# Dense SwiGLU layer computed directly in transposed layout, without the PE transposes of the hidden activations

A Trainium2 kernel in raw Bass, reviewed for correctness before it was run.

## The reference

~~~python
import math
import jax, jax.numpy as jnp
from jax import lax
import numpy as np
D_MODEL = 1024
BATCH = 1
SEQ = 256
DEPTH = 2
N_MIXERS = 2
DIFF_HEAD_DIM = 64
DIFF_HEADS = D_MODEL // (2 * DIFF_HEAD_DIM)
MOBA_HEAD_DIM = 64
MOBA_HEADS = D_MODEL // MOBA_HEAD_DIM
MOBA_BLOCK = 256
MOBA_TOPK = 3
Q_BLOCK = 128
MOBA_Q_CHUNK = 16
D_FF = 2816
N_EXPERTS = 8
TOP_K_EXPERTS = 2
D_EXPERT = 3584
NORM_EPS = 1e-6
SUBLN_EPS = 1e-5
N_DIFF_LAYERS = (DEPTH + 1) // 2
N_MOBA_LAYERS = DEPTH // 2
kernel_name = 'hybrid_diffattn_moba_moe_trunk'
def alibi_slopes(n_heads):
    return jnp.asarray(2.0 ** (-8.0 * np.arange(1, n_heads + 1) / n_heads), dtype=jnp.float32)
def rms_norm(x, g, eps=NORM_EPS):
    x32 = x.astype(jnp.float32)
    y = x32 * lax.rsqrt(jnp.mean(x32 * x32, axis=-1, keepdims=True) + eps)
    return (y * g.astype(jnp.float32)).astype(x.dtype)
def swiglu(u, w_gate, w_up, w_down):
    return (jax.nn.silu(u @ w_gate) * (u @ w_up)) @ w_down
def diff_attention(h, w_qkv, w_o, lam, subln, layer_idx):
    B, S, _ = h.shape
    H, d = DIFF_HEADS, DIFF_HEAD_DIM
    q, k, v = jnp.split(h @ w_qkv, 3, axis=-1)
    q = q.reshape(B, S, H, 2, d).transpose(0, 2, 3, 1, 4)
    k = k.reshape(B, S, H, 2, d).transpose(0, 2, 3, 1, 4)
    v = v.reshape(B, S, H, 2 * d).transpose(0, 2, 1, 3)
    lam_init = 0.8 - 0.6 * math.exp(-0.3 * layer_idx)
    l32 = lam.astype(jnp.float32)
    lam_full = jnp.exp(jnp.sum(l32[0] * l32[1])) - jnp.exp(jnp.sum(l32[2] * l32[3])) + lam_init
    slopes = alibi_slopes(H)
    key_pos = jnp.arange(S)
    scale = d ** -0.5
    def query_block(start):
        qb = lax.dynamic_slice_in_dim(q, start, Q_BLOCK, axis=3)
        s = jnp.einsum('bhiqd,bhikd->bhiqk', qb, k).astype(jnp.float32) * scale
        dist = (start + jnp.arange(Q_BLOCK))[:, None] - key_pos[None, :]
        bias = -slopes[:, None, None] * dist.astype(jnp.float32)
        s = jnp.where(dist >= 0, s + bias[None, :, None], -jnp.inf)
        p = jax.nn.softmax(s, axis=-1)
        a = p[:, :, 0] - lam_full * p[:, :, 1]
        return jnp.einsum('bhqk,bhkd->bhqd', a.astype(v.dtype), v)
    o = lax.map(query_block, jnp.arange(0, S, Q_BLOCK))
    o = o.transpose(1, 0, 3, 2, 4).reshape(B, S, H, 2 * d)
    o = rms_norm(o, subln, SUBLN_EPS) * (1.0 - lam_init)
    return o.reshape(B, S, H * 2 * d) @ w_o
def moba_attention(h, w_qkv, w_o):
    B, S, _ = h.shape
    H, d, BLK = MOBA_HEADS, MOBA_HEAD_DIM, MOBA_BLOCK
    q, k, v = jnp.split(h @ w_qkv, 3, axis=-1)
    q = q.reshape(B, S, H, d).transpose(0, 2, 1, 3)
    k = k.reshape(B, S, H, d).transpose(0, 2, 1, 3)
    v = v.reshape(B, S, H, d).transpose(0, 2, 1, 3)
    NB = -(-S // BLK)
    pad = NB * BLK - S
    k_blocks = jnp.pad(k, ((0, 0), (0, 0), (0, pad), (0, 0))).reshape(B, H, NB, BLK, d)
    v_blocks = jnp.pad(v, ((0, 0), (0, 0), (0, pad), (0, 0))).reshape(B, H, NB, BLK, d)
    k_mean = jnp.mean(k_blocks, axis=3)
    k_eff = min(MOBA_TOPK, NB)
    b_idx = jnp.arange(B)[:, None, None, None]
    h_idx = jnp.arange(H)[None, :, None, None]
    slopes = alibi_slopes(H)
    scale = d ** -0.5
    def query_chunk(start):
        qc = lax.dynamic_slice_in_dim(q, start, MOBA_Q_CHUNK, axis=2)
        t = start + jnp.arange(MOBA_Q_CHUNK)
        own = start // BLK
        gate = jnp.einsum('bhqd,bhnd->bhqn', qc, k_mean).astype(jnp.float32)
        gate = jnp.where(jnp.arange(NB) < own, gate, -jnp.inf)
        _, sel = lax.top_k(gate, k_eff)
        valid = jnp.arange(k_eff) < own
        k_sel = k_blocks[b_idx, h_idx, sel]
        v_sel = v_blocks[b_idx, h_idx, sel]
        s_sel = jnp.einsum('bhqd,bhqjsd->bhqjs', qc, k_sel).astype(jnp.float32) * scale
        pos_sel = sel[..., None] * BLK + jnp.arange(BLK)
        dist_sel = (t[:, None, None] - pos_sel).astype(jnp.float32)
        s_sel = jnp.where(valid[:, None], s_sel - slopes[None, :, None, None, None] * dist_sel, -jnp.inf)
        k_own = lax.dynamic_index_in_dim(k_blocks, own, axis=2, keepdims=False)
        v_own = lax.dynamic_index_in_dim(v_blocks, own, axis=2, keepdims=False)
        s_own = jnp.einsum('bhqd,bhsd->bhqs', qc, k_own).astype(jnp.float32) * scale
        dist_own = t[:, None] - (own * BLK + jnp.arange(BLK))[None, :]
        s_own = jnp.where(dist_own >= 0,
                          s_own - slopes[None, :, None, None] * dist_own.astype(jnp.float32),
                          -jnp.inf)
        scores = jnp.concatenate([s_sel.reshape(B, H, MOBA_Q_CHUNK, k_eff * BLK), s_own], axis=-1)
        p = jax.nn.softmax(scores, axis=-1).astype(v.dtype)
        p_sel = p[..., :k_eff * BLK].reshape(B, H, MOBA_Q_CHUNK, k_eff, BLK)
        p_own = p[..., k_eff * BLK:]
        return (jnp.einsum('bhqjs,bhqjsd->bhqd', p_sel, v_sel)
                + jnp.einsum('bhqs,bhsd->bhqd', p_own, v_own))
    o = lax.map(query_chunk, jnp.arange(0, S, MOBA_Q_CHUNK))
    o = o.transpose(1, 0, 3, 2, 4).reshape(B, S, H * d)
    return o @ w_o
def moe_swiglu(h, router, w_gate, w_up, w_down):
    B, S, D = h.shape
    tok = h.reshape(B * S, D)
    logits = (tok @ router).astype(jnp.float32)
    top_v, top_i = lax.top_k(logits, TOP_K_EXPERTS)
    w = jax.nn.softmax(top_v, axis=-1)
    gates = jnp.sum(jax.nn.one_hot(top_i, N_EXPERTS, dtype=jnp.float32) * w[..., None], axis=1)
    out = jnp.zeros_like(tok)
    for e in range(N_EXPERTS):
        out = out + gates[:, e:e + 1].astype(tok.dtype) * swiglu(tok, w_gate[e], w_up[e], w_down[e])
    return out.reshape(B, S, D)
def setup_inputs(seed: int = 0) -> dict:
    key = jax.random.key(seed)
    ks = jax.random.split(key, 18)
    D = D_MODEL
    nrm = jax.random.normal
    return {
        'x': nrm(ks[0], (BATCH, SEQ, D), jnp.float32),
        'norm_mix': 1.0 + 0.02 * nrm(ks[1], (DEPTH, D), jnp.float32),
        'norm_ffn': 1.0 + 0.02 * nrm(ks[2], (DEPTH, D), jnp.float32),
        'diff_w_qkv': nrm(ks[3], (N_DIFF_LAYERS, D, 3 * D), jnp.float32) * D ** -0.5,
        'diff_w_o': nrm(ks[4], (N_DIFF_LAYERS, D, D), jnp.float32) * D ** -0.5,
        'diff_lambda': 0.1 * nrm(ks[5], (N_DIFF_LAYERS, 4, DIFF_HEAD_DIM), jnp.float32),
        'diff_subln': 1.0 + 0.02 * nrm(ks[6], (N_DIFF_LAYERS, 2 * DIFF_HEAD_DIM), jnp.float32),
        'moba_w_qkv': nrm(ks[7], (N_MOBA_LAYERS, D, 3 * D), jnp.float32) * D ** -0.5,
        'moba_w_o': nrm(ks[8], (N_MOBA_LAYERS, D, D), jnp.float32) * D ** -0.5,
        'ffn_w_gate': nrm(ks[9], (N_DIFF_LAYERS, D, D_FF), jnp.float32) * D ** -0.5,
        'ffn_w_up': nrm(ks[10], (N_DIFF_LAYERS, D, D_FF), jnp.float32) * D ** -0.5,
        'ffn_w_down': nrm(ks[11], (N_DIFF_LAYERS, D_FF, D), jnp.float32) * D_FF ** -0.5,
        'moe_router': nrm(ks[12], (N_MOBA_LAYERS, D, N_EXPERTS), jnp.float32) * D ** -0.5,
        'moe_w_gate': nrm(ks[13], (N_MOBA_LAYERS, N_EXPERTS, D, D_EXPERT), jnp.float32) * D ** -0.5,
        'moe_w_up': nrm(ks[14], (N_MOBA_LAYERS, N_EXPERTS, D, D_EXPERT), jnp.float32) * D ** -0.5,
        'moe_w_down': nrm(ks[15], (N_MOBA_LAYERS, N_EXPERTS, D_EXPERT, D), jnp.float32) * D_EXPERT ** -0.5,
        'final_norm': 1.0 + 0.02 * nrm(ks[16], (D,), jnp.float32),
    }
def reference(x, norm_mix, norm_ffn, diff_w_qkv, diff_w_o, diff_lambda, diff_subln,
              moba_w_qkv, moba_w_o, ffn_w_gate, ffn_w_up, ffn_w_down,
              moe_router, moe_w_gate, moe_w_up, moe_w_down, final_norm):
    h = x
    for i in range(DEPTH):
        j = i // N_MIXERS
        u = rms_norm(h, norm_mix[i])
        if i % N_MIXERS == 0:
            mix = diff_attention(u, diff_w_qkv[j], diff_w_o[j], diff_lambda[j], diff_subln[j], i)
        else:
            mix = moba_attention(u, moba_w_qkv[j], moba_w_o[j])
        h = h + mix
        u = rms_norm(h, norm_ffn[i])
        if i % 2 == 0:
            ffn = swiglu(u, ffn_w_gate[j], ffn_w_up[j], ffn_w_down[j])
        else:
            ffn = moe_swiglu(u, moe_router[j], moe_w_gate[j], moe_w_up[j], moe_w_down[j])
        h = h + ffn
    return rms_norm(h, final_norm)
_drawn_inputs = setup_inputs
def setup_inputs(seed=0):
    import zlib
    import numpy as np
    out = dict(_drawn_inputs(seed))
    spreads = {}
    factors = {}
    for name, (base, spread) in spreads.items():
        noise = np.random.default_rng([zlib.crc32(name.encode()), seed]).standard_normal(out[name].shape)
        drawn = base * np.exp(spread * noise) if base else spread * noise
        out[name] = __import__('jax').numpy.asarray(drawn.astype(out[name].dtype))
    for name, factor in factors.items():
        out[name] = (out[name] * factor).astype(out[name].dtype)
    return out
~~~

## The kernel before

This version passed the check below.

Parts that the change does not touch are left out, as marked.

~~~python
import math
from contextlib import ExitStack
import numpy as np
import concourse.bass as bass
from concourse import mybir
F32 = mybir.dt.float32
F32R = mybir.dt.float32r
I32 = mybir.dt.int32
U32 = mybir.dt.uint32
ALU = mybir.AluOpType
ACT = mybir.ActivationFunctionType
AX = mybir.AxisListType
P = 128
GROUP = 512
RING = 7
HL = 6
AHEAD = 5
GS = 8
SLOT = GS * GROUP
POOL_EVERY = 4
POOL_GS = GS // POOL_EVERY
BIG = 1e30
def trunk(nc, x, norm_mix, norm_ffn, diff_w_qkv, diff_w_o, diff_lambda, diff_subln, moba_w_qkv, moba_w_o,
          ffn_w_gate, ffn_w_up, ffn_w_down, moe_router, moe_w_gate, moe_w_up, moe_w_down, final_norm, out):
    _, T, D = x.shape
    TB = T // P
    KD = D // P
    FF = ffn_w_gate.shape[2]
    E, DE = moe_w_gate.shape[1], moe_w_gate.shape[3]
    W = 512
    NF = -(-FF // W)
    NE = DE // W
    FBW = W // P
    PAIRS = D // P
    UNITS = PAIRS * TB
    EPS, SUB_EPS, SUB = 1e-6, 1e-5, 1.0 - (0.8 - 0.6 * math.exp(0.0))
    LAM_INIT = 0.8 - 0.6 * math.exp(0.0)
    SCALE = 64 ** -0.5
# ... lines 39 to 67 left out
    NS = len(slots)
    first_group = [sum(g for _, g in slots[:s]) for s in range(NS + 1)]
    NG = first_group[NS]
    STEPS = UNITS + 2
    FILL = ([5, 3, 4, 3, 3, 3, 3, 3, 3, 2, 0, 0, 0, 1, 1, 1, 0, 0], [5, 3, 4, 3, 3, 3, 3, 3, 3, 2, 0, 0, 0, 1, 1, 1, 1, 1])
    LATE = 2
    HALF_BUILD = 12
# ... lines 75 to 89 left out
    IS = len(item_slots)
    IG = GS * IS
    assert IS % RING == 0 and IG % HL == 0 and all(g == GS for _, g in slots[-RING:])
    with ExitStack() as ctx:
        def sb(name, shape, dt=F32, stack=ctx):
            return stack.enter_context(nc.sbuf_tensor(name, shape, dt))
        def sem(name):
            return ctx.enter_context(nc.semaphore(name))
# ... lines 98 to 122 left out
        head_rstd = sb("head_rstd", [P, TB, PAIRS])
        attn = ExitStack()
        qT = sb("qT", [P, PAIRS, T], F32, attn)
        kT = sb("kT", [P, PAIRS, T], F32, attn)
        val = sb("val", [P, TB, D], F32, attn)
        probs = sb("probs", [P, 2, 2, T], F32, attn)
        lam = probs[:, 0, 0, :].rearrange("p (a d) -> p a d", a=4)
        lam_prod = probs[:, 0, 1, 0:64]
        junk = sb("junk", [P, P], F32, attn)
        probsT = sb("probsT", [P, 2, 4, P], F32, attn)
        dist = sb("dist", [P, 3 * P], F32, attn)
        attn.close()
        hid = sb("hid", [P, TB, W])
        gain = hid[:, :, :].rearrange("p b n -> p (b n)")
        hhi = sb("hhi", [P, FBW, T], F32R)
        hlo = sb("hlo", [P, FBW, T], F32R)
        ihi = sb("ihi", [P, KD, P], F32R)
        ilo = sb("ilo", [P, KD, P], F32R)
        yhi = sb("yhi", [P, D], F32R)
        ylo = sb("ylo", [P, D], F32R)
        pick = sb("pick", [P, TB, P], F32R)
        pickT = sb("pickT", [P, T], F32R)
        eqA = sb("eqA", [P, TB, P])
        gate_of_slot = sb("gate_of_slot", [P, 1])
        rt_hi = sb("rt_hi", [P, KD, E], F32R)
        rt_lo = sb("rt_lo", [P, KD, E], F32R)
# ... lines 149 to 174 left out
        psA = ctx.enter_context(nc.psum_tensor("psA", [P, 2, W], F32))
        psB = ctx.enter_context(nc.psum_tensor("psB", [P, 2, W], F32))
        psY = ctx.enter_context(nc.psum_tensor("psY", [P, 4, W], F32))
# ... lines 178 to 242 left out
        add_done = sem("add_done")
        m_silu = sem("m_silu")
        m_hid = sem("m_hid")
        m_hidT = sem("m_hidT")
        m_hhi = sem("m_hhi")
        m_hlo = sem("m_hlo")
        out_rows = sem("out_rows")
        stored = sem("stored")
        block = ctx.enter_context(nc.Block())
        def repeat(ap, dim, n):
            layout = [list(d) for d in ap.ap]
            return bass.AP(ap.tensor, ap.offset, layout[:dim] + [[0, n]] + layout[dim:])
        def f(ap):
            return ap.bitcast(F32)
        def ring_group(s, g):
            return ring[:, s % RING, g * GROUP:(g + 1) * GROUP]
        def wait_group(eng, n):
            if by_pool[n]:
                eng.wait_ge(lo_pool, pool_upto[n + 1])
            else:
                eng.wait_ge(lo_dve, dve_upto[n + 1])
        def n_items(eng):
            eng.wait_ge(table_set, 1)
            return eng.value_load(extra[0:1, 0:1], min_val=0, max_val=3) + E
        def slot_landed(i, j):
# ... lines 268 to 278 left out
        BUILDS = [("norm", 0), ("attn", 0), ("norm", 1), ("norm", 2), ("attn", 1), ("norm", 3)]
        ROWS_BEFORE = [0, 2, 4, 6, None, 8]
        GAIN_ROW = (0, 2 * KD, KD, 3 * KD)
        PARTS = [[(half, tb) for half in range(2) for tb in range(TB)]] * 4 + \
                [[(half, tb) for tb in range(TB) for half in range(2)]]
        ROWS_GAINED = 11
# ... lines 285 to 341 left out
        def _(act):
            split = [0]
            def split_to(n):
                for m in range(split[0], min(n, NG)):
# ... lines 346 to 350 left out
                    if m >= HL:
                        act.wait_ge(group_used, m - HL + 1)
                    nc.scalar.copy(whi[:, m % HL, :], ring_group(s, g)).then_inc(hi_done, 1)
                split[0] = max(split[0], min(n, NG))
            def square_sums(norm):
                for part, (half, tb) in enumerate(PARTS[norm]):
# ... lines 357 to 363 left out
                    nc.scalar.activation(rowbuf[:, tb, cs], res[:, tb, cs], ACT.Square, scale=D ** -0.5,
                                         accum_out=ssq[:, norm, half, tb:tb + 1]).then_inc(ssq_done, 1)
            def build(b, first=0, last=KD // 2):
                kind, j = BUILDS[b]
                for q in range(first, last):
# ... lines 369 to 392 left out
            def copy_probT(layer, u):
# ... lines 394 to 396 left out
                if u >= 2:
                    act.wait_ge(pv_done, n - 1)
                nc.scalar.copy(probsT[:, u % 2, 0:blocks, :], psY[:, 2, 0:blocks * P]).then_inc(probT_out, 1)
            def head_square(u):
                pair, tb = u // TB, u % TB
# ... lines 402 to 407 left out
            def copy_out(layer, j):
                half, kind = divmod(j, 3)
                act.wait_ge(group_used, first_group[first_slot["qkv", layer] + j + 1])
                ps = psA if j % 2 == 0 else psB
                if kind == 0:
# ... lines 413 to 423 left out
            for layer in range(2):
# ... lines 425 to 451 left out
                split_to(first_group[first_slot["wo", layer] + 1] - LATE + AHEAD)
                build(3 * layer + 1, 2, 4)
                if layer == 1:
                    act.dma_start(gain, norm_ffn[1].partition_broadcast(P)).then_inc(gain_in, 16)
                split_to(first_group[first_slot["wo", layer] + 2] + AHEAD)
                square_sums(2 * layer + 1)
                if layer == 0:
                    build(2)
                    for c in range(NF):
                        w = width[c]
                        split_to(first_group[gate_slot[c] + 1] + AHEAD)
                        act.wait_ge(group_used, first_group[gate_slot[c] + 1])
                        nc.scalar.activation(hid[:, :, 0:w], psA[:, :, 0:w], ACT.Silu).then_inc(silu_done, 1)
                        last = down_slot[c - 1] if c else up_slot[c]
                        split_to(first_group[last + 1] + AHEAD)
                        for q in range(w // (2 * P)):
                            act.wait_ge(hidT_done, 2 * c + q + 1)
                            nc.scalar.copy(hhi[:, 2 * q:2 * q + 2, :], psB[:, q, :]).then_inc(hhi_done, 1)
                    split_to(first_group[first_slot["qkv", 1]] + AHEAD)
            act.wait_ge(router_in, 16)
            nc.scalar.copy(rt_hi[:, :, :], rt[:, :, :]).then_inc(rt_split, 1)
            nc.scalar.copy(count[:, 0, :], ones[:, :])
            nc.scalar.copy(count[:, 1, :], before[:, :]).then_inc(count_set, 1)
            build(5)
            for tb in range(TB):
                act.wait_ge(rows_done, ROWS_GAINED + tb)
                act.wait_ge(logit_mm, 1)
                if tb == 1:
                    act.wait_ge(wdiff, 1)
                    nc.scalar.activation(wtmp[:, 0, :], wtmp[:, 1, :], ACT.Exp).then_inc(wexp, 1)
                nc.scalar.copy(xhi[:, :, :].rearrange("p k t -> p (k t)")[:, tb * D:(tb + 1) * D],
                               rowbuf[:, tb, :]).then_inc(rowhi_done, 1)
            def item_split(i, first, last):
                for m in range(first, last):
                    j, g = m // GS, m % GS
                    r = (NS + j) % RING
                    if g == 0:
                        act.wait_ge(slot_full[r], slot_landed(i, j))
                    act.wait_ge(group_used, used_at(i, m - HL + 1))
                    nc.scalar.copy(whi[:, (NG + m) % HL, :], ring[:, r, g * GROUP:(g + 1) * GROUP]).then_inc(hi_done, 1)
            def gather_hi(i):
                for q in range(2):
                    act.wait_ge(gather_mm, 2 * i + (q + 1))
                    nc.scalar.copy(ihi[:, 4 * q:4 * q + 4, :], psY[:, 2 + q, :]).then_inc(ihi_done, 1)
            def hidden_hi(i, c):
                act.wait_ge(m_hidT, i * NE + (c + 1))
                nc.scalar.copy(hhi[:, :, 0:P], psB[:, 1, :].rearrange("p (b t) -> p b t", t=P)).then_inc(m_hhi, 1)
            nc.scalar.activation(small[:, 8:9], ones[:, 0:1], ACT.Silu)
            item_split(0, 0, AHEAD)
            gather_hi(0)
            n = n_items(act)
            with act.Fori(0, n) as i:
                done = AHEAD
                for c in range(NE):
                    stop = GS * (item_slot["gate", c] + 1) + AHEAD
                    item_split(i, done, stop)
                    done = stop
                    if c:
                        hidden_hi(i, c - 1)
                    act.wait_ge(group_used, used_at(i, stop - AHEAD))
                    nc.scalar.activation(hid[:, 0, :], psA[:, 0, :], ACT.Silu).then_inc(m_silu, 1)
                stop = GS * item_slot["down", NE - 1] + AHEAD
                item_split(i, done, stop)
                hidden_hi(i, NE - 1)
                gather_hi(i + 1)
                item_split(i, stop, IG)
                item_split(i + 1, 0, AHEAD)
                act.wait_ge(group_used, used_at(i, IG))
                act.wait_ge(pickT_set, 2 * i + 2)
                nc.scalar.activation(yhi[:, :], psY[:, 0:2, :].rearrange("p b n -> p (b n)"), ACT.Copy,
                                     scale=gate_of_slot[:, 0:1]).then_inc(yhi_done, 1)
            act.dma_start(gain, final_norm.partition_broadcast(P)).then_inc(gain_in, 16)
            square_sums(4)
        @block.gpsimd
        def _(pool):
# ... lines 527 to 551 left out
            def halve_to(n):
                for m in range(halved[0], min(n, NG)):
                    if by_pool[m]:
                        s, g = group_of[m]
                        pool.wait_ge(hi_done, m + 1)
                        nc.gpsimd.tensor_tensor(wlo[:, m % HL, :], ring_group(s, g), f(whi[:, m % HL, :]),
                                                ALU.subtract).then_inc(lo_pool, 1)
                halved[0] = max(halved[0], min(n, NG))
            def root(norm):
# ... lines 561 to 586 left out
            for tb in range(TB):
                pool.wait_ge(rowhi_done, tb + 1)
                part = slice(tb * D, (tb + 1) * D)
                nc.gpsimd.tensor_tensor(xlo[:, :, :].rearrange("p k t -> p (k t)")[:, part], rowbuf[:, tb, :],
                                        f(xhi[:, :, :]).rearrange("p k t -> p (k t)")[:, part],
                                        ALU.subtract).then_inc(rowlo_done, 1)
            n = n_items(pool)
            with pool.Fori(0, n) as i:
                for m in range(POOL_EVERY - 1, IG, POOL_EVERY):
                    j, g = m // GS, m % GS
                    pool.wait_ge(hi_done, used_at(i, m + 1))
                    nc.gpsimd.tensor_tensor(wlo[:, (NG + m) % HL, :], ring[:, (NS + j) % RING, g * GROUP:(g + 1) * GROUP],
                                            f(whi[:, (NG + m) % HL, :]), ALU.subtract).then_inc(lo_pool, 1)
            root(4)
        @block.vector
        def _(dve):
# ... lines 603 to 608 left out
            def halve_to(n):
                for m in range(halved[0], min(n, NG)):
                    if not by_pool[m]:
                        s, g = group_of[m]
                        dve.wait_ge(hi_done, m + 1)
                        nc.vector.tensor_tensor(wlo[:, m % HL, :], ring_group(s, g), f(whi[:, m % HL, :]),
                                                ALU.subtract).then_inc(lo_dve, 1)
                halved[0] = max(halved[0], min(n, NG))
            def norm_diag(norm):
                for tb in range(TB):
                    dve.wait_ge(rstd_done, TB * norm + tb + 1)
                    nc.vector.tensor_scalar(rowbuf[:, tb, 0:P], ident[:, :], rstd[:, norm, tb:tb + 1], None,
                                            ALU.mult).then_inc(rows_done, 1)
            def build(b, first=0, last=KD // 2):
                kind, j = BUILDS[b]
                for q in range(first, last):
# ... lines 625 to 653 left out
            def combine(u):
# ... lines 655 to 659 left out
                nc.vector.scalar_tensor_tensor(
                    out=probs[:, u % 2, 0, 0:keys], in0=probs[:, u % 2, 1, 0:keys], scalar=mix[:, u:u + 1],
                    in1=probs[:, u % 2, 0, 0:keys], op0=ALU.mult, op1=ALU.add).then_inc(mixed, 1)
            def invert(u):
                dve.wait_ge(exp_done, UNITS + u + 1)
                nc.vector.reciprocal(prob_inv[:, 1, u, :], prob_sum[:, 1, u, :]).then_inc(mixed, 1)
            def output_rows(layer, u):
# ... lines 667 to 669 left out
                if layer == 0:
                    nc.vector.tensor_scalar(rows_, psY[:, 3, 0:P], prob_inv[:, 0, u, 0:1], None,
                                            ALU.mult).then_inc(o_done, 1)
                else:
                    dve.wait_ge(mixed, UNITS + u + 1)
                    nc.vector.tensor_tensor(rows_.rearrange("p (i d) -> p i d", i=2),
                                            psY[:, 3, 0:P].rearrange("p (i d) -> p i d", i=2),
                                            repeat(prob_inv[:, 1, u, :], 2, 64), ALU.mult).then_inc(o_done, 1)
            def norm_heads(half):
                dve.wait_ge(o_rstd, half + 1)
# ... lines 680 to 684 left out
            def update_residual(end, bank):
                halve_to(end + AHEAD)
                for half in range(2):
                    dve.wait_ge(group_used, end - 1 + half)
                    for tb in range(TB):
                        r = res[:, tb, half * W:(half + 1) * W]
                        nc.vector.tensor_tensor(r, bank(tb, half), r, ALU.add).then_inc(res_done, 1)
            def add_to_residual(tb, ps):
                r = res[:, tb, :]
                return nc.vector.tensor_tensor(r, ps.rearrange("p b n -> p (b n)"), r, ALU.add)
# ... lines 695 to 703 left out
            nc.vector.tensor_scalar(gain_cols[:, 4 * KD:4 * KD + 1], psA[:, 0, 4 * KD:4 * KD + 1], SUB, None,
                                    ALU.mult).then_inc(gains_set, 1)
            for layer in range(2):
                for q in range(KD // 2):
# ... lines 708 to 741 left out
                build(3 * layer + 1, 2, 4)
                end = first_group[first_slot["wo", layer] + 2]
                update_residual(end, lambda tb, half: (psA, psB)[tb][:, half, :])
                if layer == 1:
                    break
                norm_diag(1)
                build(2)
                for c in range(NF):
                    w = width[c]
                    halve_to(first_group[up_slot[c] + 1] + AHEAD)
                    dve.wait_ge(silu_done, c + 1)
                    dve.wait_ge(group_used, first_group[up_slot[c] + 1])
                    nc.vector.tensor_tensor(hid[:, :, 0:w], psB[:, :, 0:w], hid[:, :, 0:w], ALU.mult).then_inc(hid_done, 1)
                    last = down_slot[c - 1] if c else up_slot[c]
                    halve_to(first_group[last + 1] + AHEAD)
                    for q in range(w // (2 * P)):
                        dve.wait_ge(hhi_done, 2 * c + q + 1)
                        nc.vector.tensor_tensor(
                            hlo[:, 2 * q:2 * q + 2, :].rearrange("p k t -> p (k t)"), psB[:, q, :],
                            f(hhi[:, 2 * q:2 * q + 2, :]).rearrange("p k t -> p (k t)"), ALU.subtract).then_inc(hlo_done, 1)
                end = first_group[first_slot["qkv", 1]]
                update_residual(end, lambda tb, half: psY[:, 2 * tb + half, :])
                norm_diag(2)
            dve.wait_ge(rt_split, 1)
            nc.vector.tensor_tensor(rt_lo[:, :, :], rt[:, :, :], f(rt_hi[:, :, :]), ALU.subtract).then_inc(rt_split, 1)
            norm_diag(3)
            build(5)
            nc.vector.tensor_scalar(first_place[:, :], expert_no[:, :], float(P), None, ALU.mult)
            nc.vector.tensor_scalar(jump_base[:, :], expert_no[:, :], -float(P), float(P * (E - 1)), ALU.mult, ALU.add)
            nc.vector.memset(over[:, 0:5], 0.0)
            nc.vector.memset(over2[:, 0:2], 0.0)
            link(nc.vector.memset(over4[:, 0:4], 0.0))
            def expert_rows(tb):
                nc.vector.scalar_tensor_tensor(out=rowbuf[:, tb, :], in0=res[:, tb, :], scalar=rstd[:, 3, tb:tb + 1],
                                               in1=gain, op0=ALU.mult, op1=ALU.mult).then_inc(rows_done, 1)
            dve.wait_ge(gain_in, 16)
            dve.wait_ge(turn_done, 4 * 6)
            expert_rows(0)
            dve.wait_ge(logit_mm, 1)
            nc.vector.tensor_copy(logitT[:, :], psA[0:E, 0, 0:T]).then_inc(logitT_out, 1)
            dve.wait_ge(logit_mm, 2)
            link(nc.vector.tensor_copy(logit[:, :, :], psA[:, 1, 0:TB * E].rearrange("p (b e) -> p b e", e=E)))
# ... lines 784 to 788 left out
            link(ins)
            nc.vector.tensor_tensor(wtmp[:, 1, :], top[:, :, 1], top[:, :, 0], ALU.subtract).then_inc(wdiff, 1)
            link(nc.vector.tensor_copy(top_atf[:, :, :], top_at[:, :, :]))
            link(nc.vector.tensor_tensor(chosen[:, :, :, :], repeat(repeat(expert_no[:, :], 1, TB), 1, 2),
# ... lines 793 to 809 left out
            def one_hots(i):
# ... lines 811 to 821 left out
                dve.wait_ge(pick_set, 3 * i + 3)
            def item_halve(i, first, last):
                for m in range(first, last):
                    if m % POOL_EVERY != POOL_EVERY - 1:
                        dve.wait_ge(hi_done, used_at(i, m + 1))
                        g = m % GS
                        nc.vector.tensor_tensor(
                            wlo[:, (NG + m) % HL, :], ring[:, (NS + m // GS) % RING, g * GROUP:(g + 1) * GROUP],
                            f(whi[:, (NG + m) % HL, :]), ALU.subtract).then_inc(lo_dve, 1)
            def gather_lo(i):
                for q in range(2):
                    dve.wait_ge(ihi_done, 2 * i + (q + 1))
                    nc.vector.tensor_tensor(
                        ilo[:, 4 * q:4 * q + 4, :].rearrange("p k t -> p (k t)"), psY[:, 2 + q, :],
                        f(ihi[:, 4 * q:4 * q + 4, :]).rearrange("p k t -> p (k t)"), ALU.subtract).then_inc(ilo_done, 1)
            def hidden_lo(i, c):
                dve.wait_ge(m_hhi, i * NE + (c + 1))
                nc.vector.tensor_tensor(hlo[:, :, 0:P], psB[:, 1, :].rearrange("p (b t) -> p b t", t=P),
                                        f(hhi[:, :, 0:P]), ALU.subtract).then_inc(m_hlo, 1)
            def add_scattered(i, tb, ps):
                dve.wait_ge(scatter_mm, TB * i + (tb + 1))
                add_to_residual(tb, ps).then_inc(add_done, 1)
            one_hots(0)
            nc.vector.tensor_tensor(extra_f[:, 0:1], over_before[:, E - 1:E], over[:, 4 + E:5 + E], ALU.add)
# ... lines 846 to 854 left out
            link(nc.vector.tensor_tensor(wgt[:, 0, :], first_wgt[:, :], wtmp[:, 0, :], ALU.mult))
            nc.vector.tensor_tensor(wgt[:, 1, :], first_wgt[:, :], wgt[:, 0, :], ALU.subtract).then_inc(wgt_set, 1)
            n = n_items(dve)
            item_halve(0, 0, AHEAD)
            gather_lo(0)
            with dve.Fori(0, n) as i:
                done = AHEAD
                for c in range(NE):
                    stop = GS * (item_slot["gate", c] + 1) + AHEAD
                    item_halve(i, done, stop)
                    if c == 0:
                        add_scattered(i, 0, psY[:, 2:4, :])
                    else:
                        hidden_lo(i, c - 1)
                    done, stop = stop, GS * (item_slot["up", c] + 1) + AHEAD
                    item_halve(i, done, stop)
                    done = stop
                    dve.wait_ge(m_silu, i * NE + (c + 1))
                    dve.wait_ge(group_used, used_at(i, stop - AHEAD))
                    nc.vector.tensor_tensor(hid[:, 0, :], psB[:, 0, :], hid[:, 0, :], ALU.mult).then_inc(m_hid, 1)
                    if c == 0:
                        add_scattered(i, 1, psY[:, 2:4, :])
                    if c == 1:
                        dve.wait_ge(pickT_mm, i + 1)
                        nc.vector.tensor_copy(pickT[:, :], psA[:, 1, 0:T]).then_inc(pickT_set, 1)
                        nc.vector.tensor_copy(gate_of_slot[:, :], psA[:, 1, T:T + 1]).then_inc(pickT_set, 1)
                    if c == 2:
                        one_hots(i + 1)
                stop = GS * item_slot["down", NE - 1] + AHEAD
                item_halve(i, done, stop)
                hidden_lo(i, NE - 1)
                gather_lo(i + 1)
# ... lines 887 to 889 left out
                nc.vector.scalar_tensor_tensor(out=ylo[:, :], in0=psY[:, 0:2, :].rearrange("p b n -> p (b n)"),
                                               scalar=gate_of_slot[:, 0:1], in1=f(yhi[:, :]), op0=ALU.mult,
                                               op1=ALU.subtract).then_inc(ylo_done, 1)
            for tb in range(TB):
                add_scattered(n, tb, psA[:, :, :] if tb else psY[:, 2:4, :])
            dve.wait_ge(gain_in, 32)
            for tb in range(TB):
                dve.wait_ge(rstd_done, TB * 4 + tb + 1)
                nc.vector.scalar_tensor_tensor(out=rowbuf[:, tb, :], in0=res[:, tb, :], scalar=rstd[:, 4, tb:tb + 1],
                                               in1=gain, op0=ALU.mult, op1=ALU.mult).then_inc(out_rows, 1)
        @block.tensor
        def _(pe):
            mm = nc.tensor.matmul
            def three(ps, xh, xl, wh, wl, start, stop, shared=False):
                mm(ps, xh, wh, start=start, stop=False, skip_group_check=shared)
                mm(ps, xh, wl, start=False, stop=False, skip_group_check=shared)
                return mm(ps, xl, wh, start=False, stop=stop, skip_group_check=shared)
            def build(b, first=0, last=KD // 2):
                kind, j = BUILDS[b]
                for q in range(first, last):
# ... lines 910 to 912 left out
                        pe.wait_ge(rows_done, ROWS_BEFORE[b] + q // 2 + 1)
                    for tb in range(TB):
                        if kind == "norm" and q == 0:
                            pe.wait_ge(rows_done, ROWS_BEFORE[b] + tb + 1)
                        for k in range(2):
                            at = turned(b, q)[:, k * T + tb * P:k * T + (tb + 1) * P]
                            chunk = slice((2 * q + k) * P, (2 * q + k + 1) * P)
                            if kind == "norm":
                                ins = mm(at, res[:, tb, chunk], rowbuf[:, tb, 0:P], start=True, stop=True)
                            else:
                                ins = nc.tensor.transpose(at, rowbuf[:, tb, chunk], ident[:, :])
                    ins.then_inc(turn_done, 1)
            def cols_group(s, g, b, ps, w=W):
                n, per = first_group[s] + g, GROUP // w
                wait_group(pe, n)
                for kk in range(per):
                    k = per * g + kk
                    pe.wait_ge(xlo_done, 4 * b + k // 2 + 1)
                    for tb in range(TB):
                        xs = slice(tb * P, (tb + 1) * P)
                        ws = slice(kk * w, (kk + 1) * w)
                        ins = three(ps[:, tb, 0:w], xhi[:, k, xs], xlo[:, k, xs], whi[:, n % HL, ws],
                                    wlo[:, n % HL, ws], k == 0, k == KD - 1)
                ins.then_inc(group_used, 1)
            def cols_slot(s, b, ps, w=W):
                for g in range(slots[s][1]):
                    cols_group(s, g, b, ps, w)
            def turned_group(s, k, b, ps):
                n = first_group[s] + k
                wait_group(pe, n)
                pe.wait_ge(xlo_done, 4 * b + k // 2 + 1)
                for fb in range(4):
                    ws = slice(fb * P, (fb + 1) * P)
                    ins = three(ps[:, fb // 2, (fb % 2) * T:(fb % 2 + 1) * T], whi[:, n % HL, ws],
                                wlo[:, n % HL, ws], xhi[:, k, :], xlo[:, k, :],
                                k == 0 and fb % 2 == 0, k == KD - 1, shared=True)
                ins.then_inc(group_used, 1)
            def qkv_group(layer, j, g):
                if g == 0:
                    if j >= 2:
                        pe.wait_ge(qkv_done, 6 * layer + j - 1)
                    elif layer == 0:
                        pe.wait_ge(gains_set, 1)
                (cols_group if j % 3 == 2 else turned_group)(first_slot["qkv", layer] + j, g, 3 * layer,
                                                             psA if j % 2 == 0 else psB)
            def rows_group(s, g, left, outs, first, last):
                n, (k, half) = first_group[s] + g, divmod(g, 2)
                wait_group(pe, n)
                xh, xl = left(k)
                for tb in range(TB):
                    xs = slice(tb * P, (tb + 1) * P)
                    ins = three(outs[tb][:, half, :], xh[:, xs], xl[:, xs], whi[:, n % HL, :],
                                wlo[:, n % HL, :], first and k == 0, last and g >= slots[s][1] - 2)
                ins.then_inc(group_used, 1)
            def rows_slot(s, left, outs, first, last):
                for g in range(slots[s][1]):
                    rows_group(s, g, left, outs, first, last)
            def wo_group(layer, j, g):
                def attn_left(k):
                    if j == 0 and g == 0:
                        pe.wait_ge(xlo_done, 4 * (3 * layer + 1) + 2)
                    elif j == 1:
                        pe.wait_ge(xlo_done, 4 * (3 * layer + 1) + 2 + k // 2 + 1)
                    return xhi[:, 4 * j + k, :], xlo[:, 4 * j + k, :]
                rows_group(first_slot["wo", layer] + j, g, attn_left, (psA, psB), j == 0, j == 1)
            def fill(layer, first, last):
                for n in range(first, last):
                    s, g = group_of[n]
# ... lines 981 to 1029 left out
            nc.tensor.transpose(psA[:, 0, 0:4 * KD + 1], gain_rows[0:4 * KD + 1, :],
                                ident[0:4 * KD + 1, 0:4 * KD + 1]).then_inc(gains_T, 1)
            for layer in range(2):
                b = 3 * layer
# ... lines 1034 to 1052 left out
                    fill(layer, middle, stop)
                turn = first_group[first_slot["wo", layer] + 1] - LATE
                fill(layer, filled[layer][STEPS], turn)
                build(b + 1, 2, 4)
                fill(layer, turn, first_group[first_slot["wo", layer] + 2])
                if layer == 1:
                    break
                build(2)
                for c in range(NF + 1):
                    if c < NF:
                        if c:
                            pe.wait_ge(silu_done, c)
                        cols_slot(gate_slot[c], 2, psA, width[c])
                        if c:
                            pe.wait_ge(hlo_done, 2 * c)
                        cols_slot(up_slot[c], 2, psB, width[c])
                    if c:
                        def hidden_left(g, c=c):
                            pe.wait_ge(hlo_done, 2 * (c - 1) + g // 2 + 1)
                            return hhi[:, g, :], hlo[:, g, :]
                        rows_slot(down_slot[c - 1], hidden_left, (psY[:, 0:2, :], psY[:, 2:4, :]), c == 1, c == NF)
                    if c < NF:
                        pe.wait_ge(hid_done, c + 1)
                        for q in range(width[c] // (2 * P)):
                            for fb in range(2):
                                for tb in range(TB):
                                    ins = nc.tensor.transpose(
                                        psB[:, q, fb * T + tb * P:fb * T + (tb + 1) * P],
                                        hid[:, tb, (2 * q + fb) * P:(2 * q + fb + 1) * P], ident[:, :])
                            ins.then_inc(hidT_done, 1)
            build(5)
            pe.wait_ge(rt_split, 2)
            for k in range(KD):
                pe.wait_ge(xlo_done, 4 * 5 + k // 2 + 1)
                ins = three(psA[0:E, 0, 0:T], rt_hi[:, k, :], rt_lo[:, k, :], xhi[:, k, :], xlo[:, k, :],
                            k == 0, k == KD - 1)
            ins.then_inc(logit_mm, 1)
            pe.wait_ge(logitT_out, 1)
            for tb in range(TB):
                ins = nc.tensor.transpose(psA[:, 1, tb * E:(tb + 1) * E], logitT[:, tb * P:(tb + 1) * P], ident[0:E, 0:E])
            ins.then_inc(logit_mm, 1)
            pe.wait_ge(count_set, 1)
# ... lines 1095 to 1098 left out
            mm(psA[:, 0, 2 * E:3 * E], count[:, 0, :], member[:, 0, :], start=True, stop=False)
            mm(psA[:, 0, 2 * E:3 * E], count[:, 0, :], member[:, 1, :], start=False, stop=True).then_inc(pos_mm, 1)
            rows_hi = xhi[:, :, :].rearrange("p k t -> p (k t)")
            rows_lo = xlo[:, :, :].rearrange("p k t -> p (k t)")
            def gather(i):
                pe.wait_ge(pick_set, 3 * i + 2)
                for q in range(2):
# ... lines 1106 to 1111 left out
                    ins.then_inc(gather_mm, 1)
            def scatter(i, tb, ps, end=False):
                if tb == 0:
                    pe.wait_ge(ylo_done, i + 1)
                    pe.wait_ge(ilo_done, 2 * i + 2)
                elif not end:
                    pe.wait_ge(add_done, TB * i + tb)
                for half in range(2):
                    ws = slice(half * W, (half + 1) * W)
                    mm(ps[:, half, :], pickT[:, tb * P:(tb + 1) * P], yhi[:, ws], start=True, stop=False)
                    ins = mm(ps[:, half, :], pickT[:, tb * P:(tb + 1) * P], ylo[:, ws], start=False, stop=True)
                ins.then_inc(scatter_mm, 1)
            def hidden_turn(i, c):
                pe.wait_ge(m_hid, i * NE + (c + 1))
                for fb in range(FBW):
                    ins = nc.tensor.transpose(psB[:, 1, fb * P:(fb + 1) * P], hid[:, 0, fb * P:(fb + 1) * P], ident[:, :])
                ins.then_inc(m_hidT, 1)
            def item_slot_products(i, j):
                kind, c = item_slots[j]
                if kind == "gate" and c:
                    pe.wait_ge(m_silu, i * NE + c)
                if kind == "down":
                    pe.wait_ge(m_hlo, i * NE + (c + 1))
                for g in range(GS):
                    m = GS * j + g
                    at = (NG + m) % HL
                    wait_item_group(pe, i, m)
                    if j == 0 and g == GS // 2:
# ... lines 1140 to 1144 left out
                    else:
                        ps = (psA if kind == "gate" else psB)[:, 0, :]
                        ins = three(ps, ihi[:, g, :], ilo[:, g, :], whi[:, at, :], wlo[:, at, :], g == 0, g == KD - 1)
                    ins.then_inc(group_used, 1)
            pe.wait_ge(rowlo_done, TB)
            gather(0)
# ... lines 1151 to 1175 left out
_INS = ["x", "norm_mix", "norm_ffn", "diff_w_qkv", "diff_w_o", "diff_lambda", "diff_subln", "moba_w_qkv", "moba_w_o",
        "ffn_w_gate", "ffn_w_up", "ffn_w_down", "moe_router", "moe_w_gate", "moe_w_up", "moe_w_down", "final_norm"]
def kernel(**inputs):
# ... lines 1179 to 1182 left out
    for name in _INS:
        a = np.ascontiguousarray(inputs[name])
        arrays[f"in_{name}"] = a
        args.append(nc.dram_tensor(f"in_{name}", a.shape, mybir.dt.from_np(a.dtype), kind="ExternalInput").ap())
    args.append(nc.dram_tensor("out", inputs["x"].shape, F32, kind="ExternalOutput").ap())
# ... lines 1188 to 1190 left out
~~~

## The change

The dense feed-forward layer now multiplies with the weights as the stationary operand, so gate and up land in PSUM as [ff, token]. Silu, the product and the hi/lo split then work on one flat SBUF tile `hidT`, already in the layout that the down projection needs. This removes the PE transposes and the use of their semaphore. `psB` is also freed as soon as the product is taken, so the next up projection need not wait for the split. The MoE loop keeps its layout through a `hid` view of the same bytes.

~~~diff
--- before.py
+++ after.py
@@ -131,10 +131,11 @@
         junk = sb("junk", [P, P], F32, attn)
         probsT = sb("probsT", [P, 2, 4, P], F32, attn)
         dist = sb("dist", [P, 3 * P], F32, attn)
         attn.close()
-        hid = sb("hid", [P, TB, W])
-        gain = hid[:, :, :].rearrange("p b n -> p (b n)")
+        hidT = sb("hidT", [P, FBW, T])
+        gain = hidT[:, :, :].rearrange("p b n -> p (b n)")
+        hid = hidT[:, 0:2, :].rearrange("p b n -> p (b n)")
         hhi = sb("hhi", [P, FBW, T], F32R)
         hlo = sb("hlo", [P, FBW, T], F32R)
         ihi = sb("ihi", [P, KD, P], F32R)
         ilo = sb("ilo", [P, KD, P], F32R)
@@ -251,8 +252,10 @@
         block = ctx.enter_context(nc.Block())
         def repeat(ap, dim, n):
             layout = [list(d) for d in ap.ap]
             return bass.AP(ap.tensor, ap.offset, layout[:dim] + [[0, n]] + layout[dim:])
+        def flat(t, w):
+            return t[:, :, :].rearrange("p b n -> p (b n)")[:, 0:w * TB]
         def f(ap):
             return ap.bitcast(F32)
         def ring_group(s, g):
             return ring[:, s % RING, g * GROUP:(g + 1) * GROUP]
@@ -460,14 +463,16 @@
                     for c in range(NF):
                         w = width[c]
                         split_to(first_group[gate_slot[c] + 1] + AHEAD)
                         act.wait_ge(group_used, first_group[gate_slot[c] + 1])
-                        nc.scalar.activation(hid[:, :, 0:w], psA[:, :, 0:w], ACT.Silu).then_inc(silu_done, 1)
+                        nc.scalar.activation(flat(hidT, w), psA.rearrange("p b n -> p (b n)")[:, 0:w * TB],
+                                             ACT.Silu).then_inc(silu_done, 1)
                         last = down_slot[c - 1] if c else up_slot[c]
                         split_to(first_group[last + 1] + AHEAD)
-                        for q in range(w // (2 * P)):
-                            act.wait_ge(hidT_done, 2 * c + q + 1)
-                            nc.scalar.copy(hhi[:, 2 * q:2 * q + 2, :], psB[:, q, :]).then_inc(hhi_done, 1)
+                        act.wait_ge(hid_done, c + 1)
+                        if c:
+                            act.wait_ge(group_used, first_group[last + 1])
+                        nc.scalar.copy(flat(hhi, w), flat(hidT, w)).then_inc(hhi_done, 1)
                     split_to(first_group[first_slot["qkv", 1]] + AHEAD)
             act.wait_ge(router_in, 16)
             nc.scalar.copy(rt_hi[:, :, :], rt[:, :, :]).then_inc(rt_split, 1)
             nc.scalar.copy(count[:, 0, :], ones[:, :])
@@ -508,9 +513,9 @@
                     done = stop
                     if c:
                         hidden_hi(i, c - 1)
                     act.wait_ge(group_used, used_at(i, stop - AHEAD))
-                    nc.scalar.activation(hid[:, 0, :], psA[:, 0, :], ACT.Silu).then_inc(m_silu, 1)
+                    nc.scalar.activation(hid, psA[:, 0, :], ACT.Silu).then_inc(m_silu, 1)
                 stop = GS * item_slot["down", NE - 1] + AHEAD
                 item_split(i, done, stop)
                 hidden_hi(i, NE - 1)
                 gather_hi(i + 1)
@@ -750,16 +755,14 @@
                     w = width[c]
                     halve_to(first_group[up_slot[c] + 1] + AHEAD)
                     dve.wait_ge(silu_done, c + 1)
                     dve.wait_ge(group_used, first_group[up_slot[c] + 1])
-                    nc.vector.tensor_tensor(hid[:, :, 0:w], psB[:, :, 0:w], hid[:, :, 0:w], ALU.mult).then_inc(hid_done, 1)
+                    nc.vector.tensor_tensor(flat(hidT, w), psB.rearrange("p b n -> p (b n)")[:, 0:w * TB], flat(hidT, w),
+                                            ALU.mult).then_inc(hid_done, 1)
                     last = down_slot[c - 1] if c else up_slot[c]
                     halve_to(first_group[last + 1] + AHEAD)
-                    for q in range(w // (2 * P)):
-                        dve.wait_ge(hhi_done, 2 * c + q + 1)
-                        nc.vector.tensor_tensor(
-                            hlo[:, 2 * q:2 * q + 2, :].rearrange("p k t -> p (k t)"), psB[:, q, :],
-                            f(hhi[:, 2 * q:2 * q + 2, :]).rearrange("p k t -> p (k t)"), ALU.subtract).then_inc(hlo_done, 1)
+                    dve.wait_ge(hhi_done, c + 1)
+                    nc.vector.tensor_tensor(flat(hlo, w), flat(hidT, w), f(flat(hhi, w)), ALU.subtract).then_inc(hlo_done, 1)
                 end = first_group[first_slot["qkv", 1]]
                 update_residual(end, lambda tb, half: psY[:, 2 * tb + half, :])
                 norm_diag(2)
             dve.wait_ge(rt_split, 1)
@@ -870,9 +873,9 @@
                     item_halve(i, done, stop)
                     done = stop
                     dve.wait_ge(m_silu, i * NE + (c + 1))
                     dve.wait_ge(group_used, used_at(i, stop - AHEAD))
-                    nc.vector.tensor_tensor(hid[:, 0, :], psB[:, 0, :], hid[:, 0, :], ALU.mult).then_inc(m_hid, 1)
+                    nc.vector.tensor_tensor(hid, psB[:, 0, :], hid, ALU.mult).then_inc(m_hid, 1)
                     if c == 0:
                         add_scattered(i, 1, psY[:, 2:4, :])
                     if c == 1:
                         dve.wait_ge(pickT_mm, i + 1)
@@ -921,32 +924,28 @@
                                 ins = mm(at, res[:, tb, chunk], rowbuf[:, tb, 0:P], start=True, stop=True)
                             else:
                                 ins = nc.tensor.transpose(at, rowbuf[:, tb, chunk], ident[:, :])
                     ins.then_inc(turn_done, 1)
-            def cols_group(s, g, b, ps, w=W):
+            def cols_group(s, g, b, ps):
+                n = first_group[s] + g
+                wait_group(pe, n)
+                pe.wait_ge(xlo_done, 4 * b + g // 2 + 1)
+                for tb in range(TB):
+                    xs = slice(tb * P, (tb + 1) * P)
+                    ins = three(ps[:, tb, :], xhi[:, g, xs], xlo[:, g, xs], whi[:, n % HL, :], wlo[:, n % HL, :],
+                                g == 0, g == KD - 1)
+                ins.then_inc(group_used, 1)
+            def turned_group(s, g, b, ps, w=W):
                 n, per = first_group[s] + g, GROUP // w
                 wait_group(pe, n)
                 for kk in range(per):
                     k = per * g + kk
                     pe.wait_ge(xlo_done, 4 * b + k // 2 + 1)
-                    for tb in range(TB):
-                        xs = slice(tb * P, (tb + 1) * P)
-                        ws = slice(kk * w, (kk + 1) * w)
-                        ins = three(ps[:, tb, 0:w], xhi[:, k, xs], xlo[:, k, xs], whi[:, n % HL, ws],
-                                    wlo[:, n % HL, ws], k == 0, k == KD - 1)
-                ins.then_inc(group_used, 1)
-            def cols_slot(s, b, ps, w=W):
-                for g in range(slots[s][1]):
-                    cols_group(s, g, b, ps, w)
-            def turned_group(s, k, b, ps):
-                n = first_group[s] + k
-                wait_group(pe, n)
-                pe.wait_ge(xlo_done, 4 * b + k // 2 + 1)
-                for fb in range(4):
-                    ws = slice(fb * P, (fb + 1) * P)
-                    ins = three(ps[:, fb // 2, (fb % 2) * T:(fb % 2 + 1) * T], whi[:, n % HL, ws],
-                                wlo[:, n % HL, ws], xhi[:, k, :], xlo[:, k, :],
-                                k == 0 and fb % 2 == 0, k == KD - 1, shared=True)
+                    for fb in range(w // P):
+                        ws = slice(kk * w + fb * P, kk * w + (fb + 1) * P)
+                        ins = three(ps[:, fb // 2, (fb % 2) * T:(fb % 2 + 1) * T], whi[:, n % HL, ws],
+                                    wlo[:, n % HL, ws], xhi[:, k, :], xlo[:, k, :],
+                                    k == 0 and fb % 2 == 0, k == KD - 1, shared=True)
                 ins.then_inc(group_used, 1)
             def qkv_group(layer, j, g):
                 if g == 0:
                     if j >= 2:
@@ -1061,26 +1060,18 @@
                 for c in range(NF + 1):
                     if c < NF:
                         if c:
                             pe.wait_ge(silu_done, c)
-                        cols_slot(gate_slot[c], 2, psA, width[c])
+                        for g in range(slots[gate_slot[c]][1]):
+                            turned_group(gate_slot[c], g, 2, psA, width[c])
                         if c:
-                            pe.wait_ge(hlo_done, 2 * c)
-                        cols_slot(up_slot[c], 2, psB, width[c])
+                            pe.wait_ge(hid_done, c)
+                        for g in range(slots[up_slot[c]][1]):
+                            turned_group(up_slot[c], g, 2, psB, width[c])
                     if c:
-                        def hidden_left(g, c=c):
-                            pe.wait_ge(hlo_done, 2 * (c - 1) + g // 2 + 1)
-                            return hhi[:, g, :], hlo[:, g, :]
-                        rows_slot(down_slot[c - 1], hidden_left, (psY[:, 0:2, :], psY[:, 2:4, :]), c == 1, c == NF)
-                    if c < NF:
-                        pe.wait_ge(hid_done, c + 1)
-                        for q in range(width[c] // (2 * P)):
-                            for fb in range(2):
-                                for tb in range(TB):
-                                    ins = nc.tensor.transpose(
-                                        psB[:, q, fb * T + tb * P:fb * T + (tb + 1) * P],
-                                        hid[:, tb, (2 * q + fb) * P:(2 * q + fb + 1) * P], ident[:, :])
-                            ins.then_inc(hidT_done, 1)
+                        pe.wait_ge(hlo_done, c)
+                        rows_slot(down_slot[c - 1], lambda k: (hhi[:, k, :], hlo[:, k, :]),
+                                  (psY[:, 0:2, :], psY[:, 2:4, :]), c == 1, c == NF)
             build(5)
             pe.wait_ge(rt_split, 2)
             for k in range(KD):
                 pe.wait_ge(xlo_done, 4 * 5 + k // 2 + 1)
@@ -1123,9 +1114,9 @@
                 ins.then_inc(scatter_mm, 1)
             def hidden_turn(i, c):
                 pe.wait_ge(m_hid, i * NE + (c + 1))
                 for fb in range(FBW):
-                    ins = nc.tensor.transpose(psB[:, 1, fb * P:(fb + 1) * P], hid[:, 0, fb * P:(fb + 1) * P], ident[:, :])
+                    ins = nc.tensor.transpose(psB[:, 1, fb * P:(fb + 1) * P], hid[:, fb * P:(fb + 1) * P], ident[:, :])
                 ins.then_inc(m_hidT, 1)
             def item_slot_products(i, j):
                 kind, c = item_slots[j]
                 if kind == "gate" and c:
~~~

## The check

The check is the build for the chip, then a run in the instruction-level simulator with its race detector on. The run must end, and the outputs must be finite and agree with the reference within bounds. The ways it can end:

A. it passes
B. a data race: two accesses to the same memory (SBUF, PSUM or DRAM) that nothing orders, a PSUM bank conflict among them
C. a semaphore race: a wait that different increments can meet, or an increment or clear that is not ordered with a wait and can change what the wait sees
D. deadlock or hang: instructions wait on each other for ever, whether the build finds the cycle, the simulator stops, or the run times out
E. NaN or inf turns up in an output or on the way
F. wrong values: finite, but they differ from the reference by more than the check allows
G. a read of memory that was never written or still holds another tile's data, or an access out of bounds
H. the build refuses the kernel: no space, an operand or instruction that the hardware rules do not allow, or a check of the builder such as low-precision accumulation
I. the chip stops the program with an error

## The review, before the run

**Layout.** `turned_group` writes ff block `fb` at flat column `fb*T + t`, which is the order `flat(hhi, w)` stores and `hhi[:, k, :]` reads. For w=512, `flat` covers 1024 columns. For the last chunk (w=256) it covers 512, that is `fb` 0 and 1. The weight slice `kk*w + fb*P` matches the old `kk*w` packing. Safe.

**PSUM flags.** Two `fb` blocks share a bank, and only `k == 0 and fb % 2 == 0` starts. The Trainium skill's PSUM page says such a start clears the bits of the whole bank in the quadrants written. The odd block's first matmul therefore overwrites. At w=256 the same holds in bank 0. Safe.

**psA, psB.** Gate(c) waits `silu_done >= c` and up(c) waits `hid_done >= c`. Each follows the single reader of that bank pair. Safe.

**hhi, hlo.** ACT waits `group_used >= first_group[last + 1]`, so down(c-1) has finished before `hhi` is overwritten. DVE inherits that through `hhi_done`. PE waits `hlo_done >= c` before down(c-1). There is one increment per chunk, six in all, and the last wait is for 6. Safe.

**Same-engine read on DVE.** The product writes `hidT` and the later subtract reads it. `hid_done` → ACT copy → `hhi_done` lies between them. Safe.

**Deadlock.** ACT splits to `first_group[last+1]+AHEAD` before it waits for `hid_done`, and DVE halves as far before it waits for `hhi_done`. PE can therefore finish down(c-1). No cycle found.

**MoE and gain views.** They cover the same bytes as before: 1024 columns for `gain`, and the first 512 for `hid`. Safe.

**Builder.** `psA.rearrange(...)` is called on the tensor handle rather than on an indexed AP. Apart from `psB.rearrange(...)`, the other visible calls index first, so a small doubt remains.

**hidT reuse: the place that deserves least trust.** Silu(c) on ACT overwrites `hidT`. DVE's `tensor_tensor(flat(hlo, w), flat(hidT, w), ...)` of chunk c-1 reads it. ACT never waits for `hlo_done`. Its only wait is `act.wait_ge(group_used, first_group[gate_slot[c] + 1])`. Formerly PE's in-order transposes were the last readers of `hid`, and this wait covered them.

Let G be the first group of gate(c). Before hlo(c-1), DVE runs `halve_to(first_group[last + 1] + AHEAD)`, which covers groups G to G+4.

- For c = 1 to 4, gate(c) has 8 groups. With Pool taking about one group in four, at least one of G+5 to G+7 should be halved by DVE after hlo(c-1). PE needs that half, so the `group_used` wait implies the read is over. The order is indirect, but it holds.
- For c = 5 the width is 2816 - 5*512 = 256, so gate(5) has only 4 groups, G to G+3. DVE's share of them was halved before hlo(4). PE can raise `group_used` to G+4 while hlo(4) is still pending.

ACT's other waits before silu(5) do not help. Its splits reach m = G+8 and need `group_used >= G+3`. The `hid_done >= 5` wait precedes hlo(4). The ring slots being split were freed several slots earlier. PE's `hlo_done >= 5` wait comes only after up(5).

So ACT's write of `hidT` columns 0 to 511 and DVE's read of columns 0 to 1023 both follow `hhi_done` = 5 with nothing between them. By likely timing the DVE read wins, since ACT still has up to four weight splits to run. Values may well be right, but a detector that follows semaphores should report a write-after-read race. An ACT wait for `hlo_done >= c` before the silu would close it.

**Numerics.** The three products and the hi/lo split are unchanged. No uninitialised read was found.

Chances: A 17%, B 70%, C 1%, D 3%, E 1%, F 2%, G 1%, H 5%, I 0%.

Forecast: B

## The result

The version failed with a data race.

~~~text
RaceCondition: Single-core race (core 0)
WRITE(hidT) without proper synchronization with prior op READ(hidT) which is DVE instruction #346, but this WRITE is only synchronized with DVE instructions through #344.
Prior Instruction I-3337 : DVE TensorTensor wait:S[hhi_done]>=5 out=[dt.float32r@hlo_set:[[1024, 128], [1, 1024]]] in=[dt.float32@hidT_set:[[1024, 128], [1, 1024]], dt.float32@hhi_set:[[1024, 128], [1, 1024]]] op=AluOpType.subtract  update:S[hlo_done]++1
Current Instruction I-1160 : ACT Activation wait:S[group_used]>=180 out=[dt.float32@hidT_set:[[1024, 128], [1, 512]]] in=[dt.float32@psA_set:[[1024, 128], [1, 512]], 0, 1, 0] func=ActivationFunctionType.Silu  update:S[silu_done]++1
~~~

## The repair

A later version passed the same check. Against the failing version:

~~~diff
--- before.py
+++ after.py
@@ -458,18 +458,20 @@
                     act.dma_start(gain, norm_ffn[1].partition_broadcast(P)).then_inc(gain_in, 16)
                 split_to(first_group[first_slot["wo", layer] + 2] + AHEAD)
                 square_sums(2 * layer + 1)
                 if layer == 0:
                     build(2)
                     for c in range(NF):
                         w = width[c]
                         split_to(first_group[gate_slot[c] + 1] + AHEAD)
                         act.wait_ge(group_used, first_group[gate_slot[c] + 1])
+                        if c:
+                            act.wait_ge(hlo_done, c)
                         nc.scalar.activation(flat(hidT, w), psA.rearrange("p b n -> p (b n)")[:, 0:w * TB],
                                              ACT.Silu).then_inc(silu_done, 1)
                         last = down_slot[c - 1] if c else up_slot[c]
                         split_to(first_group[last + 1] + AHEAD)
                         act.wait_ge(hid_done, c + 1)
                         if c:
                             act.wait_ge(group_used, first_group[last + 1])
                         nc.scalar.copy(flat(hhi, w), flat(hidT, w)).then_inc(hhi_done, 1)
                     split_to(first_group[first_slot["qkv", 1]] + AHEAD)
~~~

## Why

**The new reader.** Before the change, the last readers of `hid` in the dense loop were the PE transposes. They come ahead of the next gate products in PE program order, so ACT's wait on `group_used` for those products covered them. The change removes the transposes and makes DVE the last reader:

`nc.vector.tensor_tensor(flat(hlo, w), flat(hidT, w), f(flat(hhi, w)), ALU.subtract).then_inc(hlo_done, 1)`

On the next trip ACT writes the same bytes with the silu. Its wait did not change: `act.wait_ge(group_used, first_group[gate_slot[c] + 1])`. That wait speaks for PE, and for DVE only as far back as PE's own waits reach, here the weight halves that PE needed and the counts of earlier chunks.

**Which trip.** The read in the message waits for `S[hhi_done]>=5`. Since the code waits for `c + 1`, this is the subtract of c = 4. The write covers 512 columns, which is `w * TB` for w = 256, so it is the silu of c = 5.

The count of groups agrees. Six qkv slots and two wo slots of 8 groups make 64. Five gates, five ups and four downs of 8 groups make 112. Gate(5) therefore starts at group 176 and, with 4 groups, ends before 180. The write indeed waits for `S[group_used]>=180`.

**Why the wait does not cover the read.**
- Before the subtract of c = 4, DVE runs `halve_to(first_group[last + 1] + AHEAD)`, which is `halve_to(181)`. DVE's share of groups 176 to 180 is then done.
- PE can raise `group_used` to 180 with groups 176 to 179 alone, so nothing it needs lies after the subtract in DVE order.
- ACT's splits up to group 184 need only `group_used` 179.
- PE waits for `hlo_done` of 5 only after up(5).

The tool says the write is synchronised "through #344" while the read is #346. That fits #345 being DVE's half of group 180. The division of groups between Pool and DVE is left out, so this is a fit and not a proof.

**Why earlier trips were not named.** Gates 1 to 4 have 8 groups. DVE halves whatever it takes of the last three after the subtract of the previous chunk. If DVE takes at least one of them, PE's use of it orders the read before the silu. That the message names c = 5 agrees with this. The order in those trips would then be an accident of the group count.

**The repair.** It adds two lines before the silu: `if c:` and `act.wait_ge(hlo_done, c)`. There is one `hlo_done` increment per chunk, on the subtract itself. A count of c therefore means that the subtract of chunk c - 1 has finished reading `hidT`. This orders the two accesses directly on every trip, so it is a cure and does not merely quiet the checker. It makes no cycle: the subtract needs `hhi_done` and weight splits that ACT has already issued by then, and the repaired version passed. The repair contains nothing else.

**Not settled.** The run does not show what values would have followed if the write had overtaken the read.

## On a chip

Yes, it could do harm: ACT could overwrite `hidT` columns while DVE still reads them, which would give a wrong `hlo` for chunk 4 and wrong sums. The architecture page of the Trainium skill says the engines run independently and that unsynchronised access to the same memory is a real hazard. How often the timing would let it happen is not run; ACT has four weight splits before the silu, which favours the read.

## The review in hindsight

The review named the fault, the trip and the letter. The deciding step was to list the last reader of `hidT` anew: "ACT never waits for `hlo_done`." It then put numbers on the indirect order for each chunk width, instead of accepting that the `group_used` wait held for gates of 8 groups. The short chunk with 4 groups is where that order breaks, and the tool's `S[group_used]>=180` and 512 columns confirm it.

Two supports rested on code that is left out: Pool's share of the groups ("about one group in four") and the freeing of the ring slots. The review hedged the first and stated the second flatly; the run contradicts neither. Its doubt about `psA.rearrange(...)` on the handle is closed by the message, which shows the lowered operand `psA_set:[[1024, 128], [1, 512]]`. The remedy it proposed is the one the repair uses.

## What to carry to other kernels

When a change moves the last read of a buffer to another engine, list that buffer's readers again and check that the next writer waits on the new one. A wait that used to cover the old reader may still stand in the code and cover nothing. Where the order holds only through another engine's work, count it for every trip, the short last chunk above all: here the 4-group gate lost the order that the 8-group gates appear to have had. Check whether the writer waits for a semaphore that the last reader itself raises, and for the right count; in this kernel that wait did not depend on the chunk width.
